# A change to a kernel

A Trainium2 kernel in Tile for eight cores. Each change is traced through the code before it is run; then its result is given, and at the end why.

## The inputs

From the reference program:

~~~python
D_MODEL = 1024
BATCH = 1
SEQ = 1024
DEPTH = 1
DEC_BATCH = 1
DEC_SEQ = 256
PAST_LEN = 128
D_PLE = 256
D_CONV = D_MODEL // 2
D_RWKV = D_MODEL // 2
HEAD_SIZE = 64
N_HEADS = D_RWKV // HEAD_SIZE
LORA_W = 64
LORA_A = 64
LORA_G = 128
D_FF = 11 * D_MODEL // 4
NORM_EPS = 1e-6
GN_EPS = HEAD_SIZE * 1e-5
IN_SIZES = (D_CONV, D_CONV, D_CONV, D_RWKV, D_RWKV, D_RWKV,
            LORA_W + LORA_A, LORA_W + LORA_A, LORA_G, D_MODEL, D_MODEL)
IN_COLS = sum(IN_SIZES)
kernel_name = 'hybrid_bidir_conv_rwkv7_encoder'
_drawn_inputs = setup_float32
def setup_float32(seed: int = 0) -> dict:
    key = jax.random.key(0)
    ks = iter(jax.random.split(key, 48))
    L = DEPTH
    def nrm(shape, scale):
        return scale * jax.random.normal(next(ks), shape, jnp.float32)
    def gain(shape):
        return 1.0 + nrm(shape, 0.05)
    return {
        'x_prompt': nrm((BATCH, SEQ, D_MODEL), 1.0),
        'x_sample': nrm((DEC_BATCH, DEC_SEQ, D_MODEL), 1.0),
        'p_prompt': nrm((DEPTH, BATCH, SEQ, D_PLE), 1.0),
        'p_sample': nrm((DEPTH, DEC_BATCH, DEC_SEQ, D_PLE), 1.0),
        'norm_mix_pre': gain((L, D_MODEL)),
        'norm_mix_post': gain((L, D_MODEL)),
        'norm_ffn_pre': gain((L, D_MODEL)),
        'norm_ffn_post': gain((L, D_MODEL)),
        'norm_ple_post': gain((L, D_MODEL)),
        'w_in': nrm((L, D_MODEL, IN_COLS), D_MODEL ** -0.5),
        'conv_w': nrm((L, 3, D_CONV), 3 ** -0.5),
        'conv_b': nrm((L, D_CONV), 0.02),
        'w_branch_a': nrm((L, D_CONV, D_MODEL), D_CONV ** -0.5),
        'shift_mu': jax.random.uniform(next(ks), (L, 2, LORA_W + LORA_A), jnp.float32, 0.2, 0.8),
        'decay_w0': -3.0 + nrm((L, 2, D_RWKV), 1.5),
        'decay_w2': nrm((L, 2, LORA_W, D_RWKV), 0.1),
        'iclr_a0': nrm((L, 2, D_RWKV), 0.5),
        'iclr_a2': nrm((L, 2, LORA_A, D_RWKV), LORA_A ** -0.5),
        'gate_g2': nrm((L, LORA_G, D_RWKV), LORA_G ** -0.5),
        'k_k': 0.85 + nrm((L, D_RWKV), 0.05),
        'k_a': 1.0 + nrm((L, D_RWKV), 0.05),
        'r_k': nrm((L, N_HEADS, HEAD_SIZE), 0.1),
        'gn_w': gain((L, D_RWKV)),
        'gn_b': nrm((L, D_RWKV), 0.02),
        'w_branch_b': nrm((L, D_RWKV, D_MODEL), D_RWKV ** -0.5),
        'w_out': nrm((L, D_MODEL, D_MODEL), D_MODEL ** -0.5),
        'w_up': nrm((L, D_MODEL, 2 * D_FF), D_MODEL ** -0.5),
        'ffn_conv_w': nrm((L, 3, 2 * D_FF), 3 ** -0.5),
        'ffn_conv_b': nrm((L, 2 * D_FF), 0.02),
        'w_down': nrm((L, D_FF, D_MODEL), D_FF ** -0.5),
        'w_ple': nrm((L, D_PLE, D_MODEL), D_PLE ** -0.5),
        'w_ple_gate': nrm((L, D_MODEL, D_MODEL), D_MODEL ** -0.5),
    }
def setup_float32(seed=0):
    import zlib
    import numpy as np
    out = dict(_drawn_inputs(seed))
    spreads = {}
    factors = {'conv_b': 4.466,
     'decay_w2': 3.699,
     'k_k': 3.633,
     'k_a': 3.395,
     'gn_w': 3.322,
     'gn_b': 8.0,
     'ffn_conv_b': 3.845}
    for name, (base, spread) in spreads.items():
        noise = np.random.default_rng([zlib.crc32(name.encode()), seed]).standard_normal(out[name].shape)
        drawn = base * np.exp(spread * noise) if base else spread * noise
        out[name] = __import__('jax').numpy.asarray(drawn.astype(out[name].dtype))
    for name, factor in factors.items():
        out[name] = (out[name] * factor).astype(out[name].dtype)
    return out
def setup_inputs():
    return {k: jnp.asarray(v).astype(jnp.bfloat16) for k, v in setup_float32(0).items()}
~~~

## The kernel

This version passes the check below. Parts that the changes do not touch are left out, as marked.

~~~python
import contextlib
import math
import ml_dtypes
import numpy as np
import concourse.bass as bass
from concourse import mybir
BF = mybir.dt.bfloat16
F32 = mybir.dt.float32
I32 = mybir.dt.int32
ACT = mybir.ActivationFunctionType
ALU = mybir.AluOpType
AX = mybir.AxisListType
P = 128
KO = 8
CDEC = math.exp(-0.5)
UW = 1288
NL = 166
LH = 168
NF = 164
def input_shard_spec():
    h8 = ("core_a", "core_b", "hbm")
    return {
# ... lines 23 to 41 left out
    def put(name, a):
        nonlocal off
        a = np.asarray(a, dtype=np.float32).reshape(128, -1)
        cols[name] = (off, off + a.shape[1])
        parts.append(a)
        off += a.shape[1]
# ... lines 48 to 71 left out
def _mask_table():
    m = np.ones((8, 40, 1), dtype=np.float32)
    m[0, 0:2] = 0
    m[7, 2:4] = 0
    m[0, 4:6] = 0
    m[7, 38:40] = 0
    return m.reshape(8 * 40, 1).astype(ml_dtypes.bfloat16)
def kernel(tc, ins, outs):
    nc = tc.nc
    V, S, G, T, SY = nc.vector, nc.scalar, nc.gpsimd, nc.tensor, nc.sync
# ... lines 82 to 84 left out
    CW = ctab.shape[1]
    pid_s = nc.sync.partition_id()
    RG = [list(range(8))]
    def preload(name):
        tc.keep_in_program_order(S.preload_act_table_set(name))
    def tt(eng, out, a, b, op):
        return eng.tensor_tensor(out, a, b, op)
    def rsqrt_newton(pool, out, x, shape, tag, iters=2):
        y = pool.tile(shape, F32, name=f"nwy_{tag}", tag=f"nwy{shape[-1]}", bufs=2)
        t = pool.tile(shape, F32, name=f"nwt_{tag}", tag=f"nwt{shape[-1]}", bufs=2)
        V.tensor_scalar(y[:].bitcast(I32), x.bitcast(I32), 1, None, ALU.logical_shift_right)
        V.tensor_scalar(y[:].bitcast(I32), y[:].bitcast(I32), -1.0, float(0x5F3759DF), ALU.mult, ALU.add)
        for it in range(iters):
            V.scalar_tensor_tensor(t[:], x, -0.5, y[:], ALU.mult, ALU.mult)
            tt(V, t[:], t[:], y[:], ALU.mult)
            dst = out if it == iters - 1 else y[:]
            V.scalar_tensor_tensor(dst, t[:], 1.5, y[:], ALU.add, ALU.mult)
# ... lines 102 to 106 left out
    ):
        cyc = [0]
        def psw(shape, dt=F32):
            return psp.tile(shape, dt, name="psw", tag="w", bufs=5)
        def psd(shape, dt=F32):
            return psp.tile(shape, dt, name="psd", tag="d", bufs=3)
        def psx(shape, dt=F32):
            cyc[0] += 1
            return psw(shape, dt) if cyc[0] % 8 < 5 else psd(shape, dt)
        ct = pp.tile([P, CW], BF, name="ct")
        def cc(name):
            a, b = ccol[name]
            return ct[:, a:b]
        ident = cc("ident")
        u_own = pp.tile([P, KO, LH], BF, name="u_own")
        yb = pp.tile([P, 4, NL], BF, name="yb", tag="yb")
        tg = pp.tile([P, 16, NL], BF, name="tg")
        ma = pp.tile([P, KO, NL], BF, name="ma")
        xe = pp.tile([P, KO, LH], BF, name="xe")
        xo = xe[:, :, 1:167]
        pT = pp.tile([P, 2, NF], BF, name="pT")
        vec = pp.tile([P, 58], F32, name="vec")
        fcv = pp.tile([P, 4, 44], F32, name="fcv")
        send = pp.tile([P, 8, NL], BF, name="send")
        recv = pp.tile([P, 8, NL], BF, name="recv")
        bcon = pp.tile([P, 4], F32, name="bcon")
        V.memset(bcon[:, 0:1], 1e-6)
        G.memset(send[:], 0.0)
        WB = 5
        wq = []
        def wblk(src3, parts=P, pool=None, tag="wblk", bufs=WB, after=None):
            t = (pool or wp).tile([P, 4096], BF, name="wblk", tag=tag, bufs=bufs)
            a, b = src3.shape[1], src3.shape[2]
            if after is not None:
                S.copy(t[0:1, 0:1], after)
            v = t[0:parts, 0:a * b].rearrange("p (a b) -> p a b", a=a)
            nc.sync.dma_start(out=v, in_=src3)
            return v
        w_in = ins["w_in"][0]
        def win_cols(c0, n):
            return w_in[:, c0:c0 + n].rearrange("(ko ki) n -> ki ko n", ki=P)
        kp_cm = tc.sbuf_pool(name="wkv", bufs=1, side="left")
# ... lines 149 to 151 left out
        if True:
            uT = kp.tile([P, KO, 1280], BF, name="uT", tag="U20")
            xab = kp.tile([P, 2, 1024], BF, name="xab", tag="X0")
            xa, xb = xab[:, 0, :], xab[0:40, 1, :]
            mk = ka.tile([40, 1], BF, name="mk")
# ... lines 157 to 165 left out
            v1 = ka.tile([64, P], BF, name="v1")
            nc.scalar.dma_start(out=v1[0:8, :], in_=ins["norm_mix_pre"][0].rearrange("(r c) -> r c", c=P))
            nc.scalar.dma_start(out=v1[56:58, :], in_=ins["shift_mu"][0])
            wA = kp.tile([P, KO, 576], BF, name="wA", tag="W10")
# ... lines 170 to 172 left out
            xs = kp.tile([P, 10, 1024], BF, name="xs", tag="B20")
# ... lines 174 to 186 left out
            hb = kp.tile([P, 5, 64], BF, name="hb")
# ... lines 188 to 190 left out
            wl2 = ka.tile([P, 2, P], BF, name="wl2")
            brow = ka.tile([P, 2, 2, 64], BF, name="brow")
# ... lines 193 to 198 left out
            g2 = ka.tile([P, 64], BF, name="g2")
            nc.sync.dma_start(out=g2[:], in_=ins["gate_g2"][0])
            v2 = ka.tile([44, 4, P], BF, name="v2")
# ... lines 202 to 207 left out
            xgs = kp.tile([P, 2, KO, LH], BF, name="xgs", tag="X1")
# ... lines 209 to 226 left out
            omu = kp.tile([P, 2], F32, name="omu")
# ... lines 228 to 232 left out
            rso = ka.tile([P, LH], F32, name="rso")
            S.activation(rso[:], ps[:], ACT.Ln, bias=bcon[:, 0:1], scale=1.0 / 1024)
            S.activation(rso[:], rso[:], ACT.Exp, scale=-0.5)
            zn = ka.tile([P, 3, LH], F32, name="zn", tag="th", bufs=2)
            tt(V, zn[:], zps[:], rso[:].unsqueeze(1).to_broadcast([P, 3, LH]), ALU.mult)
            zs = ka.tile([P, 3, NF], BF, name="zs")
            zq = ka.tile([P, 2, NF], F32, name="zq", tag="th", bufs=2)
# ... lines 240 to 246 left out
            zr = ka.tile([P, 8, 3, NF], BF, name="zr")
            with tc.collective(replica_groups=RG, shared_outs=[zr[:]], sems=1) as cx:
                (zsem,) = cx.sems
                inc = cx.remote_dma_broadcast_einops(zr[:].rearrange("p r a f -> p r (a f)"), zs[:].rearrange("p a f -> p (a f)"), remote_sem=zsem, repeat="R p f -> S p R f")
                cx.wait_inc(zsem, inc, acquire=[zr[:]], expected_ns=4500)
            wAs = wA
            for ko in range(KO):
                V.tensor_scalar(wA[:, ko, 0:192], wA[:, ko, 0:192], vec[:, ko:ko + 1], None, ALU.mult)
            ss = kp.tile([P, 10], F32, name="ss")
            rs = kp.tile([P, 10], F32, name="rs")
            rkv = kp.tile([P, 10, 3, 64], BF, name="rkv")
# ... lines 258 to 260 left out
            sig = ka.tile([P, 10, 2, 2, 64], BF, name="sig")
            kkr = ka.tile([P, 10, 64], BF, name="kkr")
            kka = ka.tile([P, 10, 64], BF, name="kka")
            k1 = ka.tile([P, 10, 64], BF, name="k1")
            sq = ka.tile([P, 10, 64], F32, name="sq", tag="sq")
            bv = kp.tile([P, 10, 64], BF, name="bv")
            s10 = ka.tile([P, 10], F32, name="s10")
            rk10 = ka.tile([P, 10], F32, name="rk10")
            b10 = kp.tile([P, 10], F32, name="b10")
            nb = ka.tile([P, 10, 2, 64], BF, name="nb")
            kd = ka.tile([P, 10, 2, 64], BF, name="kd")
            nkk = ka.tile([P, 10, 64], BF, name="nkk")
            asig = sig[:, :, :, 1, :]
            eR = kp.tile([P, 4, 10, 2, 64], BF, name="eR", tag="Z")
            PQKR = ka.tile([P, 4, 10, 2, 64], BF, name="PQKR")
            Q2 = kp.tile([P, 10, 2, 64], BF, name="Q2")
            K2 = kp.tile([P, 10, 2, 64], BF, name="K2")
            X = [kp.tile([P, 2, 10, P], BF, name=f"X{q}", tag=f"X{q}") for q in range(2)]
            TT = kp.tile([P, 10, 4, P], BF, name="TT", tag="W10")
            GM = kp.tile([P, 2, 10, 4, P], BF, name="GM", tag="B20")
            def hbc(q, a, b):
                return hb[:, q, :].unsqueeze(1).to_broadcast([P, b - a, 64])
            def p_rkv(i2s):
                pss = []
                for i2 in i2s:
                    for i in (2 * i2, 2 * i2 + 1):
                        junk = ka.tile([P, 1024], BF, name="junk", tag="junk", bufs=1)
# ... lines 288 to 299 left out
                ms2 = ka.tile([P, b - a], F32, name="ms2", tag="ms2", bufs=2)
# ... lines 301 to 304 left out
            def zl(i, d):
                if i < 8:
                    return zr[:, i, d, 0:128]
                return zsm[:, d, 4 * (i - 8):4 * (i - 7), :].rearrange("p a b -> p (a b)")
            def p_lora(i2s):
                for i2 in i2s:
                    ps = psw([P, 2, 2, 128])
                    for h in range(2):
                        for d in range(2):
                            T.matmul(ps[:, h, d, :], zl(2 * i2 + h, d), wl2[:, d, :], start=True, stop=False)
                            T.matmul(ps[:, h, d, :], cc("ones"), brow[:, d, :, :].rearrange("p a b -> p (a b)"), start=False, stop=True)
                    th = ka.tile([P, 512], F32, name="th", tag="th", bufs=2)
                    S.activation(th[:], ps[:].rearrange("p a b c -> p (a b c)"), ACT.Tanh, scale=0.5)
                    V.tensor_scalar(sig[:, 2 * i2:2 * i2 + 2].rearrange("p i d a n -> p (i d a n)"),
                                    th[:], 0.5, 0.5, ALU.mult, ALU.add)
            def p_kk(a, b):
                n = b - a
                kr = kkr[:, a:b, :]
                tt(V, kr, k_[:, a:b], hbc(0, a, b), ALU.mult)
                tt(V, sq[:, a:b, :], kr, kr, ALU.mult)
                V.tensor_reduce(s10[:, a:b], sq[:, a:b, :], AX.X, ALU.add)
                V.tensor_scalar(s10[:, a:b], s10[:, a:b], 1e-24, None, ALU.max)
                rsqrt_newton(ka, rk10[:, a:b], s10[:, a:b], [P, n], f"kk{a}", iters=3)
                tt(V, kr, kr, rk10[:, a:b].unsqueeze(2).to_broadcast([P, n, 64]), ALU.mult)
                V.tensor_scalar(nkk[:, a:b, :], kr, -1.0, None, ALU.mult)
                tt(V, kka[:, a:b, :], k_[:, a:b], hbc(1, a, b), ALU.mult)
                tt(V, k1[:, a:b, :], k_[:, a:b], kka[:, a:b, :], ALU.subtract)
            def p_dec(a, b):
                for i0 in range(a, b, 4):
                    n = min(4, b - i0)
                    for q, (nm, sc) in enumerate((("tri_i", -CDEC), ("tri_x", -CDEC), ("tri_s", -CDEC))):
                        ps = psw([P, 4, 2, 64])
                        for d in range(2):
                            T.matmul(ps[:, 0:n, d, :], cc(nm + str(d)), sig[:, i0:i0 + n, d, 0, :], start=True, stop=True)
                        dst = eR[:, q, i0:i0 + n].rearrange("p i d n -> p (i d n)")
                        srcp = ps[:, 0:n].rearrange("p i d n -> p (i d n)")
                        S.activation(dst, srcp, ACT.Exp, scale=sc)
                        if q == 0:
                            S.activation(eR[:, 3, i0:i0 + n].rearrange("p i d n -> p (i d n)"), srcp, ACT.Exp, scale=CDEC)
            def p_prod(a, b):
                for d in range(2):
                    tt(V, nb[:, a:b, d, :], nkk[:, a:b], asig[:, a:b, d, :], ALU.mult)
                    tt(V, PQKR[:, 0, a:b, d, :], nb[:, a:b, d, :], eR[:, 3, a:b, d, :], ALU.mult)
                    tt(V, kd[:, a:b, d, :], kka[:, a:b], asig[:, a:b, d, :], ALU.mult)
                    tt(V, kd[:, a:b, d, :], kd[:, a:b, d, :], k1[:, a:b], ALU.add)
                    tt(V, PQKR[:, 1, a:b, d, :], kd[:, a:b, d, :], eR[:, 3, a:b, d, :], ALU.mult)
                    tt(V, PQKR[:, 2, a:b, d, :], kkr[:, a:b], eR[:, 1, a:b, d, :], ALU.mult)
                    tt(V, PQKR[:, 3, a:b, d, :], r_[:, a:b], eR[:, 0, a:b, d, :], ALU.mult)
            def p_tt(a, b):
                for c2 in range(a // 2, b // 2):
                    pt = psw([P, 2, 4, P], BF)
                    for h in range(2):
                        for q in range(4):
                            T.transpose(pt[:, h, q, :], PQKR[:, q, 2 * c2 + h].rearrange("p d n -> p (d n)"), ident)
                    S.copy(TT[:, 2 * c2:2 * c2 + 2], pt[:])
# ... lines 360 to 372 left out
            zsm = ka.tile([P, 3, 8, 32], BF, name="zsm")
# ... lines 374 to 401 left out
            pa_ = ka.tile([P, 256], BF, name="pa_")
            pb_ = ka.tile([32, 256], BF, name="pb_")
# ... lines 404 to 415 left out
            def f_conv(j):
# ... lines 417 to 420 left out
                hs = kp.tile([P, LH], F32, name="hs", tag="hs", bufs=2)
                cv = kp.tile([P, LH], F32, name="cv", tag="cv", bufs=2)
                tm = kp.tile([P, NL], F32, name="tm", tag="tm", bufs=2)
# ... lines 424 to 429 left out
            def f_gate(o0):
                while len(wg) < 4 and len(wg) * 4 < o0 + 3:
                    wg.append(wblk(win_cols(3456 + 512 * len(wg), 512), after=zs[0:1, 2, 0:1] if len(wg) < 2 else None))
                no = min(3, 16 - o0)
                ps = psd([P, 3, NL])
                for o in range(o0, o0 + no):
                    for ko in range(KO):
                        T.matmul(ps[:, o - o0, :], wg[o // 4][:, ko, 128 * (o % 4):128 * (o % 4) + 128], u_own[:, ko, 1:167], start=ko == 0, stop=ko == KO - 1)
                S.activation(tg[:, o0:o0 + no, :], ps[:, 0:no, :], ACT.Tanh, scale=0.5)
            def f_ba(o0):
                if not wa:
                    wa.append(wblk(ins["w_branch_a"][0].rearrange("(ko ki) n -> ki ko n", ki=P)))
                no = min(3, 8 - o0)
                ps = psd([P, 3, NL])
                for o in range(o0, o0 + no):
                    for ko in range(4):
                        T.matmul(ps[:, o - o0, :], wa[0][:, ko, 128 * o:128 * o + 128], yb[:, ko, :], start=ko == 0, stop=ko == 3)
                V.scalar_tensor_tensor(ma[:, o0:o0 + no, :], tg[:, o0:o0 + no, :], 1.0, ps[:, 0:no, :], ALU.add, ALU.mult)
            fills = [lambda j=j: f_conv(j) for j in range(4)] + [lambda o=o: f_gate(o) for o in range(0, 16, 3)] + [lambda o=o: f_ba(o) for o in range(0, 8, 3)]
            def fill():
                if fills:
                    fills.pop(0)()
# ... lines 452 to 460 left out
            gt = kp.tile([P, 10, 64], BF, name="gt")
# ... lines 462 to 466 left out
            rk = ka.tile([P, 10, 64], BF, name="rk", tag="junk", bufs=1)
            rkf = ka.tile([P, 10, 64], F32, name="rkf", tag="sq")
# ... lines 469 to 475 left out
            wmd = kp.tile([P, 10, 2], F32, name="wmd")
            ps = psd([P, 10, 2])
            def step_of(c, d):
                if d == 0:
                    return c
                return 7 - c if c < 8 else 17 - c
# ... lines 482 to 485 left out
            AA = kp.tile([P, 4, 2, 10, P], BF, name="AA", tag="U20")
# ... lines 487 to 502 left out
            ka_cm.__exit__(None, None, None)
            wup = ctx.enter_context(tc.sbuf_pool(name="wup", bufs=1, side="right", reuse_waits="tile"))
            for j in range(7):
                Xi, Xo = X[j % 2], X[(j + 1) % 2]
                Ai, Ao = Ab[j % 2], Ab[(j + 1) % 2]
                ATo = ATb[j % 2]
                def AT(d, c):
                    return GM[:, d, c, 0, :] if j == 0 else ATb[(j + 1) % 2][:, d, c, :]
# ... lines 511 to 532 left out
            XF = X[1]
            zpo = kp.tile([P, 5, 640], F32, name="zpo", tag="Z")
# ... lines 535 to 539 left out
            G.memset(Mbd[:], 0.0)
            tt(G, dg[:], cc("id64").unsqueeze(1).to_broadcast([P, 10, 64]), wmd[:, :, 1:2].to_broadcast([P, 10, 64]), ALU.mult)
            for a, b in ((0, 8), (8, 10)):
                ps = psw([P, 8, 64])
                pn = psw([P, 8, 64])
                for d in range(2):
                    pd = slice(64 * d, 64 * d + 64)
                    for c in range(a, b):
                        j = step_of(c, d) - a
# ... lines 549 to 552 left out
                m = b - a - 1
                tt(V, Nw[:, a:b - 1, :], pn[:, 0:m, :], wmd[:, a + 1:b, 0:1].to_broadcast([P, m, 64]), ALU.mult)
            Sst = kp.tile([P, 10, 64], BF, name="Sst")
            Sall = kp.tile([P, 10, 64], BF, name="Sall")
            G.memset(Sall[:], 0.0)
            preload("natural_log_exp_and_others")
            for a, b in ((0, 8), (8, 10)):
                for j in range(a, b - 1):
                    if j == a:
                        V.tensor_copy(Sst[:, j + 1, :], Nw[:, j, :])
                    else:
                        ps = psw([P, 64])
                        T.matmul(ps[:], Mbd[:, j, :], Sst[:, j, :], start=True, stop=True)
                        V.scalar_tensor_tensor(Sst[:, j + 1, :], ps[:], wmd[:, j + 1, 0:1], Nw[:, j, :], ALU.mult, ALU.add)
                    cb = a + b - 1 - (j + 1)
                    G.tensor_copy(Sall[0:64, j + 1, :], Sst[0:64, j + 1, :])
                    G.tensor_copy(Sall[64:128, cb, :], Sst[64:128, j + 1, :])
            for c0, n in ((8, 2), (0, 4), (4, 4)):
                ps = psw([P, 4, P])
                for d in range(2):
                    for c in range(c0, c0 + n):
                        T.matmul(ps[64 * d:64 * d + 64, c - c0, :], XF[:, d, c, 0:64], GM[:, d, c, 1, :], start=True, stop=True)
                tt(V, Re[:, c0:c0 + n, :], ps[:, 0:n, :], TT[:, c0:c0 + n, 3, :], ALU.add)
            yoall = kp.tile([P, 30, 64], BF, name="yoall", tag="X0")
            for a, b in ((8, 10), (0, 8)):
                n = b - a
                ps = psw([P, 8, 64])
                for c in range(a, b):
                    o = ps[:, c - a, :]
                    T.matmul(o, GM[:, 0, c, 3, :], v_[:, c, :], start=c == a, stop=False)
                    T.matmul(o, GM[:, 1, c, 3, :], v_[:, c, :], start=False, stop=False)
                    T.matmul(o, GM[:, 0, c, 1, :], XF[:, 0, c, 64:128], start=False, stop=False)
# ... lines 585 to 587 left out
                mu = kp.tile([P, 8], F32, name="mu", tag="mu", bufs=2)
                m2 = kp.tile([P, 8], F32, name="m2", tag="m2", bufs=2)
                va = kp.tile([P, 8], F32, name="va", tag="va", bufs=2)
                rv = kp.tile([P, 8], F32, name="rv", tag="rv", bufs=2)
# ... lines 592 to 628 left out
        wo = [wblk(ins["w_out"][0][:, 512 * q:512 * q + 512].rearrange("(ko ki) n -> ki ko n", ki=P)) for q in range(2)]
        wu = []
        for q in range(5):
            t = wup.tile([P, 2, KO, 256], BF, name="wu", tag="wu", bufs=5)
# ... lines 633 to 636 left out
        with tc.collective(replica_groups=RG, shared_outs=[recv[:]], sems=1) as cx:
            (rsem,) = cx.sems
            inc = cx.remote_dma_broadcast_einops(recv[:], send[:], remote_sem=rsem, rearrange="R p S f -> S p R f")
            cx.wait_inc(rsem, inc, acquire=[recv[:]], expected_ns=3000)
        with tc.sbuf_pool(name="post", bufs=1, side="left", reuse_waits="tile") as fp:
            mg = fp.tile([P, KO, NL], BF, name="mg")
            recv2 = pp.tile([P, 4, NL], BF, name="recv2", tag="yb")
# ... lines 644 to 646 left out
            for q in range(5, 11):
                if q < 9:
                    if q % 2:
                        t2 = fp.tile([P, 2, 2, KO, 256], BF, name="wu2", tag="big", bufs=2)
# ... lines 651 to 653 left out
                else:
                    t = wup.tile([P, 2, KO, 256], BF, name="wu", tag="wu", bufs=5)
# ... lines 656 to 659 left out
            for o0 in range(0, 8, 3):
                no = min(3, 8 - o0)
                ps = psx([P, 3, NL])
                for o in range(o0, o0 + no):
                    for h in range(4):
                        T.matmul(ps[:, o - o0, :], wbv[:, h, 128 * o:128 * o + 128], recv2[:, h, :], start=h == 0, stop=h == 3)
                V.scalar_tensor_tensor(mg[:, o0:o0 + no, :], tg[:, 8 + o0:8 + o0 + no, :], 1.0, ps[:, 0:no, :], ALU.add, ALU.mult)
                tt(V, mg[:, o0:o0 + no, :], mg[:, o0:o0 + no, :], ma[:, o0:o0 + no, :], ALU.add)
            def colsum_rstd(sqt, n, name):
                ps = psx([P, n])
                for ko in range(KO):
                    T.matmul(ps[:], cc("ones"), sqt[:, ko, :], start=ko == 0, stop=ko == KO - 1)
                rr = fp.tile([P, n], F32, name="rr_" + name, tag="rr", bufs=2)
                S.activation(rr[:], ps[:], ACT.Ln, bias=bcon[:, 0:1], scale=1.0 / 1024)
                S.activation(rr[:], rr[:], ACT.Exp, scale=-0.5)
                return rr
            def proj_norm_res(wfun, rhsf, nk, n, scale, gcol, res, out, name):
                sqt = fp.tile([P, KO, n], BF, name="sq_" + name, tag="sqt", bufs=2)
                mgt = fp.tile([P, KO, n], F32, name="mgt_" + name, tag="mgt", bufs=1)
                for o0 in range(0, 8, 3):
                    no = min(3, 8 - o0)
                    ps = psx([P, 3, n])
                    for o in range(o0, o0 + no):
                        for k in range(nk):
                            T.matmul(ps[:, o - o0, :], wfun(k, o), rhsf(k), start=k == 0, stop=k == nk - 1)
                    S.activation(sqt[:, o0:o0 + no, :], ps[:, 0:no, :], ACT.Square, scale=scale)
                    for o in range(o0, o0 + no):
                        V.tensor_scalar(mgt[:, o, :], ps[:, o - o0, :], vec[:, gcol + o:gcol + o + 1], scale, ALU.mult, ALU.mult)
                rr = colsum_rstd(sqt, n, name)
                for h in range(2):
                    hs_ = slice(4 * h, 4 * h + 4)
                    tt(V, mgt[:, hs_, :], mgt[:, hs_, :], rr[:].unsqueeze(1).to_broadcast([P, 4, n]), ALU.mult)
                    tt(V, out[:, hs_, :], mgt[:, hs_, :], res[:, hs_, :], ALU.add)
            x1 = fp.tile([P, KO, NL], F32, name="x1")
            proj_norm_res(lambda k, o: wo[o // 4][:, k, 128 * (o % 4):128 * (o % 4) + 128], lambda k: mg[:, k, :], KO, NL, 0.5, 8, xo, x1, "mix")
            sq2 = fp.tile([P, KO, NL], BF, name="sq2", tag="sqt", bufs=2)
            for h in range(2):
                S.activation(sq2[:, 4 * h:4 * h + 4, :], x1[:, 4 * h:4 * h + 4, :], ACT.Square)
            rr2 = colsum_rstd(sq2, NL, "ffn")
            u2 = fp.tile([P, KO, NL], BF, name="u2")
            for ko in range(KO):
                V.scalar_tensor_tensor(u2[:, ko, :], x1[:, ko, :], vec[:, 16 + ko:17 + ko], rr2[:], ALU.mult, ALU.mult)
            preload("gelu_apprx_tanh_and_others")
            hid = fp.tile([P, 22, NF], BF, name="hid")
# ... lines 704 to 708 left out
            for j in range(22):
# ... lines 710 to 714 left out
                for g in range(2):
                    cj = 22 * g + j
                    t = fp.tile([P, NF], F32, name=f"h{g}", tag=f"h{g}", bufs=3)
# ... lines 718 to 721 left out
                ge = fp.tile([P, NF], F32, name="ge", tag="ge", bufs=3)
                S.activation(ge[:], hh[0][:], ACT.Gelu_apprx_tanh)
                tt(G, hid[:, j, :], ge[:], hh[1][:], ALU.mult)
            preload("natural_log_exp_and_others")
            x2 = fp.tile([P, KO, NF], F32, name="x2")
            proj_norm_res(lambda k, o: wd[k // 4][:, k % 4, 128 * o:128 * o + 128], lambda k: hid[:, k, :], 22, NF, 1.0, 24, x1[:, :, 1:165], x2, "dn")
            wpg = [wblk(ins["w_ple_gate"][0][:, 512 * q:512 * q + 512].rearrange("(ko ki) n -> ki ko n", ki=P)) for q in range(2)]
            wpl = wblk(ins["w_ple"][0].rearrange("(ko ki) n -> ki ko n", ki=P))
            preload("exp_and_others")
            x2b = fp.tile([P, KO, NF], BF, name="x2b")
            for h in range(2):
                S.copy(x2b[:, 4 * h:4 * h + 4, :], x2[:, 4 * h:4 * h + 4, :])
            pw = fp.tile([P, KO, NF], BF, name="pw")
            for o0 in range(0, 8, 3):
                no = min(3, 8 - o0)
                ps = psx([P, 3, NF])
                for o in range(o0, o0 + no):
                    for k in range(2):
                        T.matmul(ps[:, o - o0, :], wpl[:, k, 128 * o:128 * o + 128], pT[:, k, :], start=k == 0, stop=k == 1)
                S.mul(pw[:, o0:o0 + no, :], ps[:, 0:no, :], 0.5)
            tq = fp.tile([P, KO, NF], F32, name="tq", tag="mgt", bufs=1)
            sq3 = fp.tile([P, KO, NF], BF, name="sq3", tag="sqt", bufs=2)
            for o0 in range(0, 8, 3):
                no = min(3, 8 - o0)
                ps = psx([P, 3, NF])
                for o in range(o0, o0 + no):
                    for k in range(KO):
                        T.matmul(ps[:, o - o0, :], wpg[o // 4][:, k, 128 * (o % 4):128 * (o % 4) + 128], x2b[:, k, :], start=k == 0, stop=k == KO - 1)
                S.activation(tq[:, o0:o0 + no, :], ps[:, 0:no, :], ACT.Tanh, scale=0.5)
                V.scalar_tensor_tensor(tq[:, o0:o0 + no, :], tq[:, o0:o0 + no, :], 1.0, pw[:, o0:o0 + no, :], ALU.add, ALU.mult)
                S.activation(sq3[:, o0:o0 + no, :], tq[:, o0:o0 + no, :], ACT.Square)
            preload("natural_log_exp_and_others")
            rr3 = colsum_rstd(sq3, NF, "ple")
            x3 = fp.tile([P, KO, NF], BF, name="x3")
            for ko in range(KO):
                V.scalar_tensor_tensor(tq[:, ko, :], tq[:, ko, :], vec[:, 32 + ko:33 + ko], rr3[:], ALU.mult, ALU.mult)
            for h in range(2):
                tt(V, x3[:, 4 * h:4 * h + 4, :], tq[:, 4 * h:4 * h + 4, :], x2[:, 4 * h:4 * h + 4, :], ALU.add)
            fin = fp.tile([P, 1024], BF, name="fin")
            fins = fp.tile([32, 1024], BF, name="fins")
            pt = psx([P, KO, P], BF)
            pt2 = psx([32, KO, P], BF)
            for ko in range(KO):
                T.transpose(pt[:, ko, :], x3[:, ko, 0:128], ident)
                T.transpose(pt2[:, ko, :], x3[:, ko, 132:164], ident)
            S.copy(fin[:], pt[:].rearrange("p a b -> p (a b)"))
            V.tensor_copy(fins[:], pt2[:].rearrange("p a b -> p (a b)"))
            ev = fp.tile([P, 8, 1024], BF, name="ev", tag="big", bufs=2)
            evs = fp.tile([32, 8, 1024], BF, name="evs", tag="big", bufs=2)
            with tc.collective(replica_groups=RG, shared_outs=[ev[:], evs[:]], sems=2) as cx:
                s1, s2 = cx.sems
                i1 = cx.remote_dma_broadcast_einops(ev[:], fin[:], remote_sem=s1, repeat="R p f -> S p R f")
                i2 = cx.remote_dma_broadcast_einops(evs[:], fins[:], remote_sem=s2, repeat="R p f -> S p R f")
                cx.wait_inc(s1, i1, acquire=[ev[:]])
                cx.wait_inc(s2, i2, acquire=[evs[:]])
            nc.sync.dma_start(out=outs[0][0].rearrange("(r p) f -> p r f", p=P), in_=ev[:])
            nc.scalar.dma_start(out=outs[1][0].rearrange("(r p) f -> p r f", p=32), in_=evs[:])
~~~

## The check

Each version is built for the chip and then run in the instruction-level simulator with its race detector on. The run must end, and the outputs must be finite and agree with the reference within bounds. A version can fail by a data race, a semaphore race, a deadlock, NaN or inf, wrong values, a read of memory that it has not written, or a refusal by the build. The simulator fills memory that was never written with NaN and refuses most reads of bytes that still belong to an earlier tile. Tile gives a tile its slot at its first write; tiles of one tag take their slots in the order in which the code first writes them, while other ready work may be reordered; a deadlock over slots is found when the kernel is built. The race detector takes semaphore waits and drains, with what follows from them, as order. Queue order serves between TensorE's matmuls and transposes, except in the row-tile case below; on another engine it does not order a compute instruction's write after an earlier compute instruction's read, whatever the distance. It also counts as data races, when nothing orders them, two engines on one PSUM bank and 32-partition quadrant, reads included; two matmuls from different row tiles of one tiling mode into one bank and quadrant; and two Pool instructions in which different Q7 cores both read or both write the same 16 partitions, the cores being counted from each operand's start partition. A wait on an engine's compute instruction covers its earlier compute instructions. Most reads of SBUF or PSUM bytes last written under another tensor's name are refused, padding included.

## Change 1, to the kernel above

~~~diff
--- before.py
+++ after.py
@@ -4,6 +4,7 @@
 import numpy as np
 import concourse.bass as bass
 from concourse import mybir
+from concourse.replica_groups import CoreAddress, get_dma_mask_from_physical, logical_to_physical_core_id
 BF = mybir.dt.bfloat16
 F32 = mybir.dt.float32
 I32 = mybir.dt.int32
@@ -539,7 +540,7 @@
             y2a = zpo[:, 4, :].rearrange("p (j k) -> p j k", k=64)
             G.memset(Mbd[:], 0.0)
             tt(G, dg[:], cc("id64").unsqueeze(1).to_broadcast([P, 10, 64]), wmd[:, :, 1:2].to_broadcast([P, 10, 64]), ALU.mult)
-            for a, b in ((0, 8), (8, 10)):
+            def p_mn(a, b):
                 ps = psw([P, 8, 64])
                 pn = psw([P, 8, 64])
                 for d in range(2):
@@ -556,7 +557,7 @@
             Sall = kp.tile([P, 10, 64], BF, name="Sall")
             G.memset(Sall[:], 0.0)
             preload("natural_log_exp_and_others")
-            for a, b in ((0, 8), (8, 10)):
+            def p_scan(a, b):
                 for j in range(a, b - 1):
                     if j == a:
                         V.tensor_copy(Sst[:, j + 1, :], Nw[:, j, :])
@@ -565,16 +566,25 @@
                         T.matmul(ps[:], Mbd[:, j, :], Sst[:, j, :], start=True, stop=True)
                         V.scalar_tensor_tensor(Sst[:, j + 1, :], ps[:], wmd[:, j + 1, 0:1], Nw[:, j, :], ALU.mult, ALU.add)
                     cb = a + b - 1 - (j + 1)
-                    G.tensor_copy(Sall[0:64, j + 1, :], Sst[0:64, j + 1, :])
+                    S.copy(Sall[0:64, j + 1, :], Sst[0:64, j + 1, :])
                     G.tensor_copy(Sall[64:128, cb, :], Sst[64:128, j + 1, :])
-            for c0, n in ((8, 2), (0, 4), (4, 4)):
-                ps = psw([P, 4, P])
-                for d in range(2):
-                    for c in range(c0, c0 + n):
-                        T.matmul(ps[64 * d:64 * d + 64, c - c0, :], XF[:, d, c, 0:64], GM[:, d, c, 1, :], start=True, stop=True)
-                tt(V, Re[:, c0:c0 + n, :], ps[:, 0:n, :], TT[:, c0:c0 + n, 3, :], ALU.add)
+            def p_re(c0, n):
+                ps = psd([P, 4, P])
+                for c in range(c0, c0 + n):
+                    T.matmul(ps[:, c - c0, :], ident, TT[:, c, 3, :], start=c == c0, stop=False)
+                    for d in range(2):
+                        T.matmul(ps[64 * d:64 * d + 64, c - c0, :], XF[:, d, c, 0:64], GM[:, d, c, 1, :], start=False, stop=c == c0 + n - 1)
+                S.copy(Re[:, c0:c0 + n, :], ps[:, 0:n, :])
+            p_mn(0, 8)
+            p_scan(0, 8)
+            p_re(0, 4)
+            p_re(4, 4)
             yoall = kp.tile([P, 30, 64], BF, name="yoall", tag="X0")
-            for a, b in ((8, 10), (0, 8)):
+            for a, b in ((0, 8), (8, 10)):
+                if a == 8:
+                    p_mn(8, 10)
+                    p_scan(8, 10)
+                    p_re(8, 2)
                 n = b - a
                 ps = psw([P, 8, 64])
                 for c in range(a, b):
@@ -665,38 +675,52 @@
                         T.matmul(ps[:, o - o0, :], wbv[:, h, 128 * o:128 * o + 128], recv2[:, h, :], start=h == 0, stop=h == 3)
                 V.scalar_tensor_tensor(mg[:, o0:o0 + no, :], tg[:, 8 + o0:8 + o0 + no, :], 1.0, ps[:, 0:no, :], ALU.add, ALU.mult)
                 tt(V, mg[:, o0:o0 + no, :], mg[:, o0:o0 + no, :], ma[:, o0:o0 + no, :], ALU.add)
-            def colsum_rstd(sqt, n, name):
-                ps = psx([P, n])
-                for ko in range(KO):
-                    T.matmul(ps[:], cc("ones"), sqt[:, ko, :], start=ko == 0, stop=ko == KO - 1)
-                rr = fp.tile([P, n], F32, name="rr_" + name, tag="rr", bufs=2)
-                S.activation(rr[:], ps[:], ACT.Ln, bias=bcon[:, 0:1], scale=1.0 / 1024)
-                S.activation(rr[:], rr[:], ACT.Exp, scale=-0.5)
-                return rr
-            def proj_norm_res(wfun, rhsf, nk, n, scale, gcol, res, out, name):
-                sqt = fp.tile([P, KO, n], BF, name="sq_" + name, tag="sqt", bufs=2)
-                mgt = fp.tile([P, KO, n], F32, name="mgt_" + name, tag="mgt", bufs=1)
-                for o0 in range(0, 8, 3):
-                    no = min(3, 8 - o0)
-                    ps = psx([P, 3, n])
-                    for o in range(o0, o0 + no):
-                        for k in range(nk):
-                            T.matmul(ps[:, o - o0, :], wfun(k, o), rhsf(k), start=k == 0, stop=k == nk - 1)
-                    S.activation(sqt[:, o0:o0 + no, :], ps[:, 0:no, :], ACT.Square, scale=scale)
-                    for o in range(o0, o0 + no):
-                        V.tensor_scalar(mgt[:, o, :], ps[:, o - o0, :], vec[:, gcol + o:gcol + o + 1], scale, ALU.mult, ALU.mult)
-                rr = colsum_rstd(sqt, n, name)
-                for h in range(2):
-                    hs_ = slice(4 * h, 4 * h + 4)
-                    tt(V, mgt[:, hs_, :], mgt[:, hs_, :], rr[:].unsqueeze(1).to_broadcast([P, 4, n]), ALU.mult)
-                    tt(V, out[:, hs_, :], mgt[:, hs_, :], res[:, hs_, :], ALU.add)
+            def expn(out, in_, scale=1.0 / 1024):
+                S.activation(out, in_, ACT.Ln, bias=bcon[0:out.shape[0], 0:1], scale=scale)
+                S.activation(out, out, ACT.Exp, scale=-0.5)
             x1 = fp.tile([P, KO, NL], F32, name="x1")
-            proj_norm_res(lambda k, o: wo[o // 4][:, k, 128 * (o % 4):128 * (o % 4) + 128], lambda k: mg[:, k, :], KO, NL, 0.5, 8, xo, x1, "mix")
-            sq2 = fp.tile([P, KO, NL], BF, name="sq2", tag="sqt", bufs=2)
+            mm = fp.tile([P, KO, NL], F32, name="mm")
+            sqs = fp.tile([P, 3, KO, NL], BF, name="sqs")
+            sxx = fp.tile([P, NL], F32, name="sxx")
+            u2 = fp.tile([P, KO, NL], BF, name="u2")
+            sqx = u2
             for h in range(2):
-                S.activation(sq2[:, 4 * h:4 * h + 4, :], x1[:, 4 * h:4 * h + 4, :], ACT.Square)
-            rr2 = colsum_rstd(sq2, NL, "ffn")
-            u2 = fp.tile([P, KO, NL], BF, name="u2")
+                S.activation(sqx[:, 4 * h:4 * h + 4, :], xo[:, 4 * h:4 * h + 4, :], ACT.Square)
+            ps = psx([P, NL])
+            for ko in range(KO):
+                T.matmul(ps[:], cc("ones"), sqx[:, ko, :], start=ko == 0, stop=ko == KO - 1)
+            S.copy(sxx[:], ps[:])
+            sums = psx([P, 3, NL])
+            for o0 in range(0, 8, 3):
+                no = min(3, 8 - o0)
+                osl = slice(o0, o0 + no)
+                ps = psx([P, 3, NL])
+                for o in range(o0, o0 + no):
+                    for k in range(KO):
+                        T.matmul(ps[:, o - o0, :], wo[o // 4][:, k, 128 * (o % 4):128 * (o % 4) + 128], mg[:, k, :], start=k == 0, stop=k == KO - 1)
+                S.activation(sqs[:, 0, osl, :], ps[:, 0:no, :], ACT.Square, scale=0.5)
+                for o in range(o0, o0 + no):
+                    V.tensor_scalar(mm[:, o, :], ps[:, o - o0, :], vec[:, 8 + o:9 + o], 0.5, ALU.mult, ALU.mult)
+                S.activation(sqs[:, 2, osl, :], mm[:, osl, :], ACT.Square)
+                tt(V, sqs[:, 1, osl, :], mm[:, osl, :], xo[:, osl, :], ALU.mult)
+                for o in range(o0, o0 + no):
+                    for q in (0, 2, 1):
+                        T.matmul(sums[:, q, :], cc("ones"), sqs[:, q, o, :], start=o == 0 and q == 0, stop=o == KO - 1 and q == 1)
+            rr = fp.tile([P, NL], F32, name="rr")
+            rr2 = fp.tile([P, NL], F32, name="rr2")
+            t2 = fp.tile([P, NL], F32, name="t2")
+            expn(rr[:], sums[:, 0, :])
+            tt(V, t2[:], sums[:, 2, :], rr[:], ALU.mult)
+            V.scalar_tensor_tensor(t2[:], sums[:, 1, :], 2.0, t2[:], ALU.mult, ALU.add)
+            tt(V, t2[:], t2[:], rr[:], ALU.mult)
+            V.scalar_tensor_tensor(t2[:], t2[:], 1.0, sxx[:], ALU.mult, ALU.add)
+            V.tensor_scalar(t2[:], t2[:], 0.0, None, ALU.max)
+            expn(rr2[:], t2[:])
+            for q in range(4):
+                e = V if q < 3 else G
+                ksl = slice(2 * q, 2 * q + 2)
+                tt(e, mm[:, ksl, :], mm[:, ksl, :], rr[:].unsqueeze(1).to_broadcast([P, 2, NL]), ALU.mult)
+                tt(e, x1[:, ksl, :], mm[:, ksl, :], xo[:, ksl, :], ALU.add)
             for ko in range(KO):
                 V.scalar_tensor_tensor(u2[:, ko, :], x1[:, ko, :], vec[:, 16 + ko:17 + ko], rr2[:], ALU.mult, ALU.mult)
             preload("gelu_apprx_tanh_and_others")
@@ -723,56 +747,102 @@
                 S.activation(ge[:], hh[0][:], ACT.Gelu_apprx_tanh)
                 tt(G, hid[:, j, :], ge[:], hh[1][:], ALU.mult)
             preload("natural_log_exp_and_others")
-            x2 = fp.tile([P, KO, NF], F32, name="x2")
-            proj_norm_res(lambda k, o: wd[k // 4][:, k % 4, 128 * o:128 * o + 128], lambda k: hid[:, k, :], 22, NF, 1.0, 24, x1[:, :, 1:165], x2, "dn")
-            wpg = [wblk(ins["w_ple_gate"][0][:, 512 * q:512 * q + 512].rearrange("(ko ki) n -> ki ko n", ki=P)) for q in range(2)]
-            wpl = wblk(ins["w_ple"][0].rearrange("(ko ki) n -> ki ko n", ki=P))
+            ev = fp.tile([P, 8, 1024], BF, name="ev", tag="big", bufs=2)
+            evs = fp.tile([32, 8, 1024], BF, name="evs", tag="big", bufs=2)
+            G.memset(ev[:].rearrange("p a b -> p (a b)").bitcast(F32), 0.0)
+            G.memset(evs[:].rearrange("p a b -> p (a b)").bitcast(F32), 0.0)
+            wpl = wblk(ins["w_ple"][0].rearrange("(ko ki) n -> ki ko n", ki=P), pool=wup, tag="wu", bufs=5)
+            wpg = [wblk(ins["w_ple_gate"][0][:, 512 * q:512 * q + 512].rearrange("(ko ki) n -> ki ko n", ki=P), pool=wup, tag="wu", bufs=5) for q in range(2)]
+            pw = fp.tile([P, KO, NF], BF, name="pw")
+            ofs = ((0, 3), (3, 3), (6, 2))
+            sqf = sqs[:, 0, :, 0:NF]
+            mf = mm[:, :, 0:NF]
+            sums2 = psd([P, NF])
+            for o0, no in ofs:
+                osl = slice(o0, o0 + no)
+                ps = psw([P, 3, NF])
+                for o in range(o0, o0 + no):
+                    for k in range(22):
+                        T.matmul(ps[:, o - o0, :], wd[k // 4][:, k % 4, 128 * o:128 * o + 128], hid[:, k, :], start=k == 0, stop=k == 21)
+                S.activation(sqf[:, osl, :], ps[:, 0:no, :], ACT.Square)
+                for o in range(o0, o0 + no):
+                    V.tensor_scalar(mf[:, o, :], ps[:, o - o0, :], vec[:, 24 + o:25 + o], None, ALU.mult)
+                    T.matmul(sums2[:], cc("ones"), sqf[:, o, :], start=o == 0, stop=o == KO - 1)
+            expn(rr[:, 0:NF], sums2[:])
             preload("exp_and_others")
             x2b = fp.tile([P, KO, NF], BF, name="x2b")
-            for h in range(2):
-                S.copy(x2b[:, 4 * h:4 * h + 4, :], x2[:, 4 * h:4 * h + 4, :])
-            pw = fp.tile([P, KO, NF], BF, name="pw")
-            for o0 in range(0, 8, 3):
-                no = min(3, 8 - o0)
-                ps = psx([P, 3, NF])
+            for q in range(4):
+                ksl = slice(2 * q, 2 * q + 2)
+                tt(V, mf[:, ksl, :], mf[:, ksl, :], rr[:, 0:NF].unsqueeze(1).to_broadcast([P, 2, NF]), ALU.mult)
+                tt(V, x2b[:, ksl, :], mf[:, ksl, :], x1[:, ksl, 1:165], ALU.add)
+            for o0, no in ofs:
+                ps = psw([P, 3, NF])
                 for o in range(o0, o0 + no):
                     for k in range(2):
                         T.matmul(ps[:, o - o0, :], wpl[:, k, 128 * o:128 * o + 128], pT[:, k, :], start=k == 0, stop=k == 1)
                 S.mul(pw[:, o0:o0 + no, :], ps[:, 0:no, :], 0.5)
-            tq = fp.tile([P, KO, NF], F32, name="tq", tag="mgt", bufs=1)
-            sq3 = fp.tile([P, KO, NF], BF, name="sq3", tag="sqt", bufs=2)
-            for o0 in range(0, 8, 3):
-                no = min(3, 8 - o0)
-                ps = psx([P, 3, NF])
-                for o in range(o0, o0 + no):
-                    for k in range(KO):
-                        T.matmul(ps[:, o - o0, :], wpg[o // 4][:, k, 128 * (o % 4):128 * (o % 4) + 128], x2b[:, k, :], start=k == 0, stop=k == KO - 1)
-                S.activation(tq[:, o0:o0 + no, :], ps[:, 0:no, :], ACT.Tanh, scale=0.5)
-                V.scalar_tensor_tensor(tq[:, o0:o0 + no, :], tq[:, o0:o0 + no, :], 1.0, pw[:, o0:o0 + no, :], ALU.add, ALU.mult)
-                S.activation(sq3[:, o0:o0 + no, :], tq[:, o0:o0 + no, :], ACT.Square)
+            tq = fp.tile([P, KO, NF], BF, name="tq")
+            tg_ = fp.tile([P, KO, NF], BF, name="tg_")
+            sq3 = sqs[:, 2, :, 0:NF]
+            gps = [psw([P, 3, NF]) for _ in ofs]
+            for k in range(KO):
+                for gi, (o0, no) in enumerate(ofs):
+                    for o in range(o0, o0 + no):
+                        T.matmul(gps[gi][:, o - o0, :], wpg[o // 4][:, k, 128 * (o % 4):128 * (o % 4) + 128], x2b[:, k, :], start=k == 0 and o == o0, stop=k == KO - 1 and o == o0 + no - 1)
+            x2T = fp.tile([P, 1024], BF, name="x2T")
+            x2Ts = fp.tile([32, 1024], BF, name="x2Ts")
+            pt = psd([P, KO, P], BF)
+            pt2 = psd([32, KO, P], BF)
+            for ko in range(KO):
+                T.transpose(pt[:, ko, :], x2b[:, ko, 0:128], ident)
+                T.transpose(pt2[:, ko, :], x2b[:, ko, 132:164], ident)
+            V.tensor_copy(x2T[:], pt[:].rearrange("p a b -> p (a b)"))
+            V.tensor_copy(x2Ts[:], pt2[:].rearrange("p a b -> p (a b)"))
+            pq = psw([P, KO, P], BF)
+            pq2 = psw([32, KO, P], BF)
+            pc = psd([P, 2])
+            pc2 = psd([32, 2])
+            for gi, (o0, no) in enumerate(ofs):
+                osl = slice(o0, o0 + no)
+                S.activation(tq[:, osl, :], gps[gi][:, 0:no, :], ACT.Tanh, scale=0.5)
+                V.scalar_tensor_tensor(tq[:, osl, :], tq[:, osl, :], 1.0, pw[:, osl, :], ALU.add, ALU.mult)
+                S.activation(sq3[:, osl, :], tq[:, osl, :], ACT.Square)
+                for o in range(o0, o0 + no):
+                    V.tensor_scalar(tg_[:, o, :], tq[:, o, :], vec[:, 32 + o:33 + o], None, ALU.mult)
+                    T.transpose(pq[:, o, :], tg_[:, o, 0:128], ident)
+                    T.transpose(pq2[:, o, :], tg_[:, o, 132:164], ident)
+                    T.matmul(pc[:, 0:1], sq3[:, o, 0:128], cc("ones")[:, 0:1], start=o == 0, stop=o == KO - 1)
+                    T.matmul(pc2[:, 0:1], sq3[:, o, 132:164], cc("ones")[:, 0:1], start=o == 0, stop=o == KO - 1)
             preload("natural_log_exp_and_others")
-            rr3 = colsum_rstd(sq3, NF, "ple")
-            x3 = fp.tile([P, KO, NF], BF, name="x3")
-            for ko in range(KO):
-                V.scalar_tensor_tensor(tq[:, ko, :], tq[:, ko, :], vec[:, 32 + ko:33 + ko], rr3[:], ALU.mult, ALU.mult)
-            for h in range(2):
-                tt(V, x3[:, 4 * h:4 * h + 4, :], tq[:, 4 * h:4 * h + 4, :], x2[:, 4 * h:4 * h + 4, :], ALU.add)
+            r3 = fp.tile([P, 1], F32, name="r3")
+            r3s = fp.tile([32, 1], F32, name="r3s")
+            expn(r3[:], pc[:, 0:1])
+            expn(r3s[:], pc2[:, 0:1])
             fin = fp.tile([P, 1024], BF, name="fin")
             fins = fp.tile([32, 1024], BF, name="fins")
-            pt = psx([P, KO, P], BF)
-            pt2 = psx([32, KO, P], BF)
-            for ko in range(KO):
-                T.transpose(pt[:, ko, :], x3[:, ko, 0:128], ident)
-                T.transpose(pt2[:, ko, :], x3[:, ko, 132:164], ident)
-            S.copy(fin[:], pt[:].rearrange("p a b -> p (a b)"))
-            V.tensor_copy(fins[:], pt2[:].rearrange("p a b -> p (a b)"))
-            ev = fp.tile([P, 8, 1024], BF, name="ev", tag="big", bufs=2)
-            evs = fp.tile([32, 8, 1024], BF, name="evs", tag="big", bufs=2)
+            V.scalar_tensor_tensor(fin[:], pq[:].rearrange("p a b -> p (a b)"), r3[:, 0:1], x2T[:], ALU.mult, ALU.add)
+            S.activation(fins[:], pq2[:].rearrange("p a b -> p (a b)"), ACT.Copy, scale=r3s[:, 0:1])
+            tt(V, fins[:], fins[:], x2Ts[:], ALU.add)
             with tc.collective(replica_groups=RG, shared_outs=[ev[:], evs[:]], sems=2) as cx:
                 s1, s2 = cx.sems
-                i1 = cx.remote_dma_broadcast_einops(ev[:], fin[:], remote_sem=s1, repeat="R p f -> S p R f")
-                i2 = cx.remote_dma_broadcast_einops(evs[:], fins[:], remote_sem=s2, repeat="R p f -> S p R f")
-                cx.wait_inc(s1, i1, acquire=[ev[:]])
-                cx.wait_inc(s2, i2, acquire=[evs[:]])
-            nc.sync.dma_start(out=outs[0][0].rearrange("(r p) f -> p r f", p=P), in_=ev[:])
-            nc.scalar.dma_start(out=outs[1][0].rearrange("(r p) f -> p r f", p=32), in_=evs[:])
+                for arm in tc.SwitchCoreId([mybir.EngineType.Pool]):
+                    node = int(arm) // 128
+                    rank = arm.logical % 8
+                    base = arm.logical - rank
+                    phys = [logical_to_physical_core_id(base + r, node) for r in range(8)]
+                    if rank == 0:
+                        cx.wait_entry_barrier(synchronizes=[])
+                        n = sum(get_dma_mask_from_physical(phys[r], phys[0]).bit_count() for r in range(1, 8))
+                        cx.wait_inc(s1, n, acquire=[ev[:]])
+                        cx.wait_inc(s2, n, acquire=[evs[:]])
+                    else:
+                        dst = CoreAddress.from_physical(phys[0])
+                        kw = dict(pid=dst.pnc, routing_id=dst.rid, dma_engine_mask=get_dma_mask_from_physical(phys[rank], phys[0]))
+                        cx.remote_dma(ev[:, rank, :], fin[:], remote_sem=s1, **kw)
+                        cx.remote_dma(evs[:, rank, :], fins[:], remote_sem=s2, **kw)
+            o0v = outs[0][0].rearrange("(r p) f -> p r f", p=P)
+            o1v = outs[1][0].rearrange("(r p) f -> p r f", p=32)
+            nc.sync.dma_start(out=o0v[:, 0, :], in_=fin[:])
+            nc.scalar.dma_start(out=o1v[:, 0, :], in_=fins[:])
+            nc.sync.dma_start(out=o0v[:, 1:8, :], in_=ev[:, 1:8, :])
+            nc.scalar.dma_start(out=o1v[:, 1:8, :], in_=evs[:, 1:8, :])
~~~

### Trace

1. The hunks in diff order.
 - An import of `CoreAddress`, `get_dma_mask_from_physical` and `logical_to_physical_core_id`.
 - The Mbd/Nw loop becomes `p_mn(a, b)` (two `psw` banks). The scan becomes `p_scan`, with the lower-half Sall copy moved from Pool to `S.copy`.
 - The Re loop becomes `p_re` (tag "d"): TT is added by an identity matmul and evacuated by ScalarE. The y loop order becomes (0,8), (8,10).
 - `proj_norm_res` is replaced in the mix stage by mm, sqs, sxx, `sums` and t2; the sum of squares of x1 is expanded algebraically.
 - In the tail, ev/evs are allocated early and zeroed, and wpl/wpg move to wup tag "wu". `gps` takes three banks, and the last norm is applied after the transposes (pq, pq2, pc, pc2).
 - The broadcast becomes a gather to rank 0, with split output DMAs.

2. `p_mn`, `p_scan`: do the split calls read anything unwritten? `p_mn(0, 8)` fills Nw[:, 0:7] and its Mbd blocks; `p_scan(0, 8)` runs j=0..6. Trip j=0 copies Nw[:,0] to Sst[:,1]. Trip j=3 multiplies Mbd[:,3] by Sst[:,3], written at j=2. Trip j=6 writes Sst[:,7], with cb=0.
 `p_scan(8, 10)` runs only j=8: Sst[:,9], Sall[0:64, 9], cb=8, after `p_mn(8, 10)`. Columns never copied stay zero from `G.memset(Sall[:], 0.0)`. Mbd's memset is above both calls. The writers cover the reads.

3. `S.copy(Sall[0:64, j + 1, :], ...)`: is there a new engine pair on Sall? Pool's memset writes the same bytes first, which is a tracked cross-engine write-after-write and receives a wait. The Pool copy writes partitions 64 to 127, disjoint from ScalarE's 0 to 63, so the two need no order. The remaining Pool pair, memset then the upper copy, is the same pair on the same bytes as before, and it too is a tracked dependency.

4. `p_re` accumulation: does a late flag wipe a partial sum? For c0=0, n=4: c=0 issues the ident matmul with `start=c == c0` over 128 partitions and columns 0:128. The Trainium skill's PSUM page states that this clears the bank's bits on every quadrant written, and that matmuls without it add where a bit is set and overwrite where it is clear.
 The two XF matmuls write partitions 0:64 and 64:128 of those columns and add. At c=1 ident has start False on columns whose bits are clear, so it overwrites, and XF then adds. At c=3 the two XF matmuls carry stop. The tile is 4·128·4 = 2048 bytes, one bank. K is 128 everywhere, so there is one row tile. The result is TT plus the product, as before. Re and its dtype are declared in left-out lines, but the old code also wrote all of Re's columns. `p_re(8, 2)` runs before the y trip that needs columns 8 and 9.

5. Loop order and the slot of yoall: X[0] holds tag "X0" and the p_re calls read XF = X[1], so yoall's slot does not wait on p_re. The end of the y loop is partly left out (lines 585 to 587 and 592 to 628); a dependence there on the order of the two trips cannot be excluded, nor is one printed.

6. Mix stage, `sums = psx([P, 3, NL])`: 3·166·4 = 1992 bytes, one bank. At o=0 the q order is 0, 2, 1; only q=0 has start. The q=2 and q=1 columns have clear bits and are overwritten; o=1..7 add. The last matmul (o=7, q=1) stops. The start matmul's input, the first Square, is also made before the other two inputs.
 Could slots lock? `cyc % 8 < 5` gives five "w", then three "d". If `sums` takes the first "d" (residue 5), the loop's three tiles take residues 6, 7, 0: two "d" and one "w". If it takes residue 6 or 7, fewer "d" follow; if it is "w", at most three more "w" follow against five slots. No loop tile needs the slot of `sums`.

7. Mix arithmetic. sqs[0] is (0.5·ps)², mm is 0.5·ps·gain, sqs[2] is mm², sqs[1] is mm·xo. rr = exp(-0.5·ln(mean+1e-6)). t2 = S2·rr, then 2·S1+t2, then ·rr, then +sxx: the sum over (mm·rr + xo)². The clamp at 0 and the 1e-6 bias keep Ln finite.
 Each VectorE instruction takes one PSUM tensor (`sums[:, q, :]`); rr, t2 and sxx are SBUF. Pool's q=3 work uses mm, rr, xo and x1, all SBUF. sqx aliases u2, under one name; its overwrite waits for the ones matmuls. The loop name t2 is rebound, but the later reads use the new tile.

8. Space. Removed: sqt 5312, mgt 5312, rr 1328, x2 5248, x3 2624 = 19824 bytes. Added: mm 5312, sqs 7968, sxx 664, three rows 1992, tq 2624, tg_ 2624, x2T and x2Ts 4096, two scalars 64 = 25344. Growth is 5520 bytes per partition. The printed tiles come to about 25 KB for pp with an estimated ct, 40960 for wp if wblk is its only tag, 40960 for wup, and about 91200 for fp: near 198 KB against about 212,800. Left-out tiles in fp, possibly a 8192-byte wd block, enter too; the total cannot be formed, and the printed part leaves room.

9. Weights in wup: a wblk tile is 4096 elements, the same as [2, 8, 256], so the tag does not grow. wpl and two wpg follow the wu tiles, whose readers are the j loop's matmuls, all earlier. wpl holds 2·1024 = 2048 elements. wd's placement is left out. A load on the sync queue waiting for a wu slot has no later consumer in front of it.

10. Tail PSUM. Tag "w" (5): three down tiles, three pw tiles, three gps, pq, pq2. The down tiles are freed by Square and `V.tensor_scalar`, the pw tiles by `S.mul`. gps, pq and pq2 then hold exactly five. Tag "d" (3): sums2, pt, pt2, pc, pc2. pc needs one of the first three freed, by expn or the two VectorE copies, none of which needs pc. No cycle exists.
 gps: k=0, o=o0 starts; other columns overwrite; k=7, last o stops. The transposes clear bits only in pt, pt2, pq and pq2, whose banks hold no accumulation; pc and pc2 have their own banks with start at o=0.

11. Tail operands: pc is sq3ᵀ times a ones column, [128,1]; pc2 is [32,1]. `expn` slices bcon to 32 for r3s. `fin` takes one PSUM tensor, a [P,1] scalar and SBUF x2T. x2T and x2Ts are copied from PSUM before use. The Copy with a per-partition scale is an ACTIVATE form the Trainium skill allows. Ln and Exp follow `preload("natural_log_exp_and_others")`; Tanh follows the exp set. Values match the old formula up to bf16 rounding of x2 and tq.

12. Gather. ev and evs are zeroed in full on every core, so cores 1 to 7 read written bytes in `ev[:, 1:8, :]`. They reuse tag "big" after wu2's readers. Both are named in `shared_outs`. On rank 0 the waits `cx.wait_inc(s1, n, acquire=[ev[:]])` and the s2 wait stand before the output reads; slot 0 comes from fin locally. Rank r writes ev[:, r], so senders are disjoint. Each semaphore has one final wait for the sum of all seven senders' mask counts.
 Are increments one per engine in the mask? The Trainium skill does not say for a remote DMA with a mask. Cores 1 to 7 now end with zeros in other ranks' rows; whether their outputs are compared depends on lines not printed.

13. Weighing. No certain fault appears. The riskiest new access is rank 0's read of ev after seven remote writes, closed by the two `wait_inc` lines with acquire, if n matches the increments. Second is the swapped y order against its left-out lines. The forecast is a pass, with doubt left on the gather's count and on the outputs of the other cores.

Verdict before the run: it passes the check (chance of passing: 69 in 100).

### Result

The version passed the check.

## Why change 1 passed

A near version read memory that it had not written, or went out of bounds:

~~~text
concourse.bass_interp.WorkerFailure: Worker process crashed during simulation: 4 (exit code 1), 7 (exit code 1)
Worker 4 raised RuntimeError: Attempt to read data for sbuf tensor ev_3479 (id: 241) accessed memory that's potentially conflicting with
- wu2_2240 (line 660, id: 143)
(The other workers' errors are in this exception's `raised`, and on stderr.)
~~~

From that version to this one:

~~~diff
--- before.py
+++ after.py
@@ -748,4 +748,8 @@
                 tt(G, hid[:, j, :], ge[:], hh[1][:], ALU.mult)
             preload("natural_log_exp_and_others")
+            ev = fp.tile([P, 8, 1024], BF, name="ev", tag="big", bufs=2)
+            evs = fp.tile([32, 8, 1024], BF, name="evs", tag="big", bufs=2)
+            G.memset(ev[:].rearrange("p a b -> p (a b)").bitcast(F32), 0.0)
+            G.memset(evs[:].rearrange("p a b -> p (a b)").bitcast(F32), 0.0)
             wpl = wblk(ins["w_ple"][0].rearrange("(ko ki) n -> ki ko n", ki=P), pool=wup, tag="wu", bufs=5)
             wpg = [wblk(ins["w_ple_gate"][0][:, 512 * q:512 * q + 512].rearrange("(ko ki) n -> ki ko n", ki=P), pool=wup, tag="wu", bufs=5) for q in range(2)]
@@ -820,6 +824,4 @@
             S.activation(fins[:], pq2[:].rearrange("p a b -> p (a b)"), ACT.Copy, scale=r3s[:, 0:1])
             tt(V, fins[:], fins[:], x2Ts[:], ALU.add)
-            ev = fp.tile([P, 8, 1024], BF, name="ev", tag="big", bufs=2)
-            evs = fp.tile([32, 8, 1024], BF, name="evs", tag="big", bufs=2)
             with tc.collective(replica_groups=RG, shared_outs=[ev[:], evs[:]], sems=2) as cx:
                 s1, s2 = cx.sems
~~~

The rule comes from the check: most reads of bytes still belonging to an earlier tile are refused. The message shows it at work.

The final output DMAs run on every core: `in_=ev[:, 1:8, :]` and `in_=evs[:, 1:8, :]`. Only rank 0 receives the gather, because each other arm sends to `phys[0]`. On ranks 1 to 7, then, no send ever writes ev or evs.

What keeps those reads legal is the pair of lines `G.memset(ev[:].rearrange("p a b -> p (a b)").bitcast(F32), 0.0)` and the same for evs. They stand after the wu2 tiles of tag "big" and cover all 8192 bf16 elements.

The near version allocates ev and evs just before the collective and has no memset. Worker 4 was refused on `ev_3479` against `wu2_2240`, the earlier tile of that tag, and worker 7 crashed too. The message does not print the reading instruction, but the code reads ev only in the output DMA.

On rank 0, wait_inc itself executes nothing. It makes later reads of ev and evs wait for the announced count; a dependent after the join waits for the largest count over the arms.

On a chip. No chip run of this version is shown, and a pass in the simulator leaves that open.

The trace in hindsight. Step 12 decided it: it saw that cores 1 to 7 read memset bytes. Its words "end with zeros in other ranks' rows" are false for row 0: `o0v[:, 0, :]` takes that core's own fin, while rows 1 to 7, its own row included, come out zero. Step 13 put rank 0's read first; the near version's failure was the other cores' read. Step 11's list of roundings, x2 and tq, is too short: tg_ and the first write of fins are bf16 as well.

The pass settles, for the simulator, the doubts on n, the other cores' outputs, the space total and the swapped y order. Steps 4, 5, 8, 9 and 12 touched left-out lines; step 8 used an estimated ct and a possible wd block.

To carry over. When a broadcast becomes a gather to one rank but every core still reads the receive buffer, check that each non-receiving core writes those bytes under that name before the read, above all when the tag's slot held another tile.
